# Expert-table phase: three gelu store buffers, gate products evacuated one bank at a time over three PSUM banks, and a later start for the gate steps

A Trainium2 kernel in raw Bass, reviewed for correctness before it was run.

## The reference

~~~python
import jax, jax.numpy as jnp
from jax import lax
import numpy as np
D_MODEL = 1024
BATCH = 1
SEQ = 512
DEPTH = 1
DEC_BATCH = 8
DEC_SEQ = 4
PAST_LEN = 4096
PAGE_SIZE = 128
D_MIX = D_MODEL
D_CONV = D_MIX // 2
CONV_GROUPS = 8
CONV_W = 3
D_MLSTM = D_MIX - D_CONV
MLSTM_HEADS = 4
MLSTM_DH = D_MLSTM // MLSTM_HEADS
MLSTM_CHUNK = 64
D_IN = 3 * D_CONV + 4 * D_MLSTM + 2 * MLSTM_HEADS
PEER_HEADS = 8
PEER_NKEYS = 128
PEER_NEXP = PEER_NKEYS * PEER_NKEYS
PEER_DKEY = 256
PEER_DHALF = PEER_DKEY // 2
PEER_TOPK = 16
PEER_BLOCK = 256
EPS = 1e-6
kernel_name = "hybrid_conv_mlstm_peer_adaln_step"
def group_rmsnorm(x, n_groups, g):
    shp = x.shape
    xf = x.astype(jnp.float32).reshape(shp[:-1] + (n_groups, shp[-1] // n_groups))
    y = xf * lax.rsqrt(jnp.mean(xf * xf, axis=-1, keepdims=True) + EPS)
    return (y.reshape(shp) * g).astype(x.dtype)
def rmsnorm(x, g):
    return group_rmsnorm(x, 1, g)
def mlstm_chunk(carry, inp):
    C, n, m = carry
    q, k, v, li, lf = inp
    L = q.shape[2]
    b = jnp.cumsum(lf, axis=-1)
    a = b + m[..., None]
    causal = jnp.tril(jnp.ones((L, L), dtype=bool))
    dmat = jnp.where(causal, b[..., :, None] - b[..., None, :] + li[..., None, :], -jnp.inf)
    mt = jnp.maximum(a, jnp.max(dmat, axis=-1))
    w_inter = jnp.exp(a - mt)
    s = jnp.einsum('bhtd,bhsd->bhts', q, k) * jnp.exp(dmat - mt[..., None])
    num = w_inter[..., None] * jnp.einsum('bhtk,bhkv->bhtv', q, C) + jnp.einsum('bhts,bhsv->bhtv', s, v)
    den = w_inter * jnp.einsum('bhtk,bhk->bht', q, n) + jnp.sum(s, axis=-1)
    h = num / jnp.maximum(jnp.abs(den), jnp.exp(-mt))[..., None]
    bl = b[..., -1]
    gl = bl[..., None] - b + li
    m_new = jnp.maximum(bl + m, jnp.max(gl, axis=-1))
    w_old = jnp.exp(bl + m - m_new)
    w_s = jnp.exp(gl - m_new[..., None])
    C_new = w_old[..., None, None] * C + jnp.einsum('bhs,bhsk,bhsv->bhkv', w_s, k, v)
    n_new = w_old[..., None] * n + jnp.einsum('bhs,bhsk->bhk', w_s, k)
    return (C_new, n_new, m_new), h
def mlstm_sequence(q, k, v, li, lf, state):
    L = q.shape[2]
    chunk = MLSTM_CHUNK if (L % MLSTM_CHUNK == 0) else L
    if chunk == L:
        return mlstm_chunk(state, (q, k, v, li, lf))
    nc = L // chunk
    def to_chunks(t):
        t = t.reshape(t.shape[:2] + (nc, chunk) + t.shape[3:])
        return jnp.moveaxis(t, 2, 0)
    xs = (to_chunks(q), to_chunks(k), to_chunks(v), to_chunks(li), to_chunks(lf))
    new_state, hs = lax.scan(mlstm_chunk, state, xs)
    hs = jnp.moveaxis(hs, 0, 2)
    return new_state, hs.reshape(hs.shape[:2] + (L, hs.shape[-1]))
def token_mixer(h, conv_state, C0, n0, m0, w_in, w_conv, b_i, b_f, g_conv, g_mlstm, w_out):
    bsz, L, _ = h.shape
    z = h @ w_in
    sizes = [D_CONV] * 3 + [D_MLSTM] * 4 + [MLSTM_HEADS] * 2
    splits = [int(s) for s in np.cumsum(sizes)[:-1]]
    xc, bg, cg, q, k, v, o, ig, fg = jnp.split(z, splits, axis=-1)
    u = cg * xc
    full = jnp.concatenate([conv_state.astype(u.dtype), u], axis=1)
    conv = w_conv[0] * full[:, 0:L]
    for j in range(1, CONV_W):
        conv = conv + w_conv[j] * full[:, j:j + L]
    y_conv = bg * conv
    new_conv = full[:, L:]
    def heads(t):
        return t.reshape(bsz, L, MLSTM_HEADS, MLSTM_DH).transpose(0, 2, 1, 3).astype(jnp.float32)
    qh = heads(q)
    kh = heads(k) * (MLSTM_DH ** -0.5)
    vh = heads(v)
    li = (ig + b_i).astype(jnp.float32).transpose(0, 2, 1)
    lf = jax.nn.log_sigmoid((fg + b_f).astype(jnp.float32)).transpose(0, 2, 1)
    state = (C0.astype(jnp.float32), n0.astype(jnp.float32), m0.astype(jnp.float32))
    (Cn, nn_, mn), hm = mlstm_sequence(qh, kh, vh, li, lf, state)
    hm = hm.transpose(0, 2, 1, 3).reshape(bsz, L, D_MLSTM)
    hm = jax.nn.sigmoid(o.astype(jnp.float32)) * hm
    y_m = group_rmsnorm(hm, MLSTM_HEADS, g_mlstm).astype(h.dtype)
    y = jnp.concatenate([group_rmsnorm(y_conv, CONV_GROUPS, g_conv), y_m], axis=-1) @ w_out
    return y, new_conv, Cn, nn_, mn
def peer(h, w_pq, sub_keys, u_tab, v_tab):
    bsz, L, D = h.shape
    T = bsz * L
    nb = -(-T // PEER_BLOCK)
    xf = jnp.pad(h.reshape(T, D), ((0, nb * PEER_BLOCK - T), (0, 0))).reshape(nb, PEER_BLOCK, D)
    def block(xb):
        q = (xb @ w_pq).reshape(PEER_BLOCK, PEER_HEADS, 2, PEER_DHALF).astype(jnp.float32)
        s = jnp.einsum('thpd,phnd->thpn', q, sub_keys.astype(jnp.float32))
        s1, i1 = lax.top_k(s[:, :, 0], PEER_TOPK)
        s2, i2 = lax.top_k(s[:, :, 1], PEER_TOPK)
        cand = (s1[..., :, None] + s2[..., None, :]).reshape(PEER_BLOCK, PEER_HEADS, PEER_TOPK * PEER_TOPK)
        cidx = (i1[..., :, None] * PEER_NKEYS + i2[..., None, :]).reshape(PEER_BLOCK, PEER_HEADS, PEER_TOPK * PEER_TOPK)
        top, pos = lax.top_k(cand, PEER_TOPK)
        eidx = jnp.take_along_axis(cidx, pos, axis=-1)
        gate = jax.nn.softmax(top, axis=-1)
        a = jnp.einsum('thkd,td->thk', u_tab[eidx], xb).astype(jnp.float32)
        act = (jax.nn.gelu(a) * gate).astype(xb.dtype)
        return jnp.einsum('thk,thkd->td', act, v_tab[eidx])
    out = lax.map(block, xf).reshape(nb * PEER_BLOCK, D)[:T]
    return out.reshape(bsz, L, D)
def run_stack(x, c, st_conv, st_C, st_n, st_m, w_mod, b_mod, g_mix, w_in, w_conv, b_i, b_f,
              g_conv, g_mlstm, w_out, g_ffn, w_pq, sub_keys, u_tab, v_tab, g_final):
    convs, Cs, ns, ms = [], [], [], []
    for l in range(DEPTH):
        mod = jax.nn.silu(c) @ w_mod[l] + b_mod[l]
        sh1, sc1, gt1, sh2, sc2, gt2 = jnp.split(mod[:, None, :], 6, axis=-1)
        h = rmsnorm(x, g_mix[l]) * (1 + sc1) + sh1
        mix, cv, Cn, nn_, mn = token_mixer(h, st_conv[l], st_C[l], st_n[l], st_m[l], w_in[l], w_conv[l],
                                         b_i[l], b_f[l], g_conv[l], g_mlstm[l], w_out[l])
        x = x + gt1 * mix
        h = rmsnorm(x, g_ffn[l]) * (1 + sc2) + sh2
        x = x + gt2 * peer(h, w_pq[l], sub_keys[l], u_tab[l], v_tab[l])
        convs.append(cv); Cs.append(Cn); ns.append(nn_); ms.append(mn)
    return rmsnorm(x, g_final), jnp.stack(convs), jnp.stack(Cs), jnp.stack(ns), jnp.stack(ms)
def setup_inputs(seed: int = 0) -> dict:
    key = jax.random.key(seed)
    ks = jax.random.split(key, 32)
    nrm = jax.random.normal
    f32 = jnp.float32
    D = D_MODEL
    return {
        "x_prompt": nrm(ks[0], (BATCH, SEQ, D), f32),
        "x_sample": nrm(ks[1], (DEC_BATCH, DEC_SEQ, D), f32),
        "c_prompt": nrm(ks[2], (BATCH, D), f32),
        "c_sample": nrm(ks[3], (DEC_BATCH, D), f32),
        "state_conv": 0.5 * nrm(ks[4], (DEPTH, DEC_BATCH, CONV_W - 1, D_CONV), f32),
        "state_mlstm_C": 0.1 * nrm(ks[5], (DEPTH, DEC_BATCH, MLSTM_HEADS, MLSTM_DH, MLSTM_DH), f32),
        "state_mlstm_n": 0.1 * nrm(ks[6], (DEPTH, DEC_BATCH, MLSTM_HEADS, MLSTM_DH), f32),
        "state_mlstm_m": 0.5 * nrm(ks[7], (DEPTH, DEC_BATCH, MLSTM_HEADS), f32),
        "w_mod": 0.5 * D ** -0.5 * nrm(ks[8], (DEPTH, D, 6 * D), f32),
        "b_mod": 0.02 * nrm(ks[9], (DEPTH, 6 * D), f32),
        "g_mix": 1.0 + 0.02 * nrm(ks[10], (DEPTH, D), f32),
        "w_in": D ** -0.5 * nrm(ks[11], (DEPTH, D, D_IN), f32),
        "w_conv": CONV_W ** -0.5 * nrm(ks[12], (DEPTH, CONV_W, D_CONV), f32),
        "b_i": 0.1 * nrm(ks[13], (DEPTH, MLSTM_HEADS), f32),
        "b_f": jnp.linspace(3.0, 6.0, MLSTM_HEADS, dtype=f32)[None, :] + 0.1 * nrm(ks[14], (DEPTH, MLSTM_HEADS), f32),
        "g_conv": 1.0 + 0.02 * nrm(ks[15], (DEPTH, D_CONV), f32),
        "g_mlstm": 1.0 + 0.02 * nrm(ks[16], (DEPTH, D_MLSTM), f32),
        "w_out": D_MIX ** -0.5 * nrm(ks[17], (DEPTH, D_MIX, D), f32),
        "g_ffn": 1.0 + 0.02 * nrm(ks[18], (DEPTH, D), f32),
        "w_pq": D ** -0.5 * nrm(ks[19], (DEPTH, D, PEER_HEADS * PEER_DKEY), f32),
        "sub_keys": PEER_DHALF ** -0.5 * nrm(ks[20], (DEPTH, 2, PEER_HEADS, PEER_NKEYS, PEER_DHALF), f32),
        "u_tab": D ** -0.5 * nrm(ks[21], (DEPTH, PEER_NEXP, D), f32),
        "v_tab": nrm(ks[22], (DEPTH, PEER_NEXP, D), f32),
        "g_final": 1.0 + 0.02 * nrm(ks[23], (D,), f32),
    }
def reference(x_prompt, x_sample, c_prompt, c_sample, state_conv, state_mlstm_C, state_mlstm_n, state_mlstm_m,
              w_mod, b_mod, g_mix, w_in, w_conv, b_i, b_f, g_conv, g_mlstm, w_out, g_ffn, w_pq, sub_keys,
              u_tab, v_tab, g_final):
    weights = (w_mod, b_mod, g_mix, w_in, w_conv, b_i, b_f, g_conv, g_mlstm, w_out, g_ffn, w_pq, sub_keys,
               u_tab, v_tab, g_final)
    bp = x_prompt.shape[0]
    z_conv = jnp.zeros((DEPTH, bp, CONV_W - 1, D_CONV), x_prompt.dtype)
    z_C = jnp.zeros((DEPTH, bp, MLSTM_HEADS, MLSTM_DH, MLSTM_DH), jnp.float32)
    z_n = jnp.zeros((DEPTH, bp, MLSTM_HEADS, MLSTM_DH), jnp.float32)
    z_m = jnp.zeros((DEPTH, bp, MLSTM_HEADS), jnp.float32)
    y_prompt, conv_p, C_p, n_p, m_p = run_stack(x_prompt, c_prompt, z_conv, z_C, z_n, z_m, *weights)
    y_sample, conv_s, C_s, n_s, m_s = run_stack(x_sample, c_sample, state_conv, state_mlstm_C, state_mlstm_n,
                                                state_mlstm_m, *weights)
    return (y_prompt, y_sample, conv_p, C_p, n_p, m_p, conv_s, C_s, n_s, m_s)
_drawn_inputs = setup_inputs
def setup_inputs(seed=0):
    import zlib
    import numpy as np
    out = dict(_drawn_inputs(seed))
    spreads = {}
    factors = {'g_conv': 50.509, 'g_mlstm': 50.652, 'g_final': 25.113, 'g_ffn': 14.475}
    for name, (base, spread) in spreads.items():
        noise = np.random.default_rng([zlib.crc32(name.encode()), seed]).standard_normal(out[name].shape)
        drawn = base * np.exp(spread * noise) if base else spread * noise
        out[name] = __import__('jax').numpy.asarray(drawn.astype(out[name].dtype))
    for name, factor in factors.items():
        out[name] = (out[name] * factor).astype(out[name].dtype)
    return out
~~~

## The kernel before

This version passed the check below.

Parts that the change does not touch are left out, as marked.

~~~python
from contextlib import ExitStack
import concourse.bass as bass
from concourse import mybir
F32 = mybir.dt.float32
F32R = mybir.dt.float32r
U32 = mybir.dt.uint32
ALU = mybir.AluOpType
ACT = mybir.ActivationFunctionType
AXX = mybir.AxisListType.X
P = 128
D = 1024
KT = D // P
TP = 512
NB, NL = 8, 4
TS = NB * NL
T = TP + TS
HF = T // 2
NH = 4
DH = 128
DC = 512
CT = DC // P
NSEQ = 1 + NB
PH, PK = 8, 16
NKEY = 128
HP = 2 * PH
MODS = [4, 5, 6, 7, 0, 1, 2, 3] + list(range(8, 24))
NMA, NMS, NMOD = 8, 20, 24
PAIR_AFTER = {n: NMA + i for i, n in enumerate((1, 2, 3, 5, 6, 7, 9, 10, 11, 13, 14, 15))}
NQ, NC, NOUT, NPQ = 16, 12, KT, HP
U_CONV = 1 + NQ
U_OUT = U_CONV + NC
U_PQ = U_OUT + NOUT
NU = U_PQ + NPQ
RAW = 6
TABS = 4
GR = 32 + NH
LOWEST = -3.0e38
BIG = 1.0e30
EPS = 1e-6
VEC = {}
# ... lines 41 to 45 left out
NVEC = _at
EOFF = [0, 512, 896, 1152]
EW = 1280
NCH = NKEY
GRP = 8
NT = 2 * NCH
TD = T - P - TS
STILES = [TD, 0, 128, 256]
NST = len(STILES)
RAGGED = 16 + 15 * 8
TB = 32
NTB = TD // TB
STEP_TOK = TB // 4
NSTEP = TD // STEP_TOK
SPL = 4
UG = 6
PB = P * TS // P
NDOT = P + PB
NIT = 2 * NDOT
L2_DOTS = 8
N_SHUF = 46
G_FIRST, G_SPAN = 47, 64
N_GELU = NCH + 2
N_FOLD = NCH + 40
AFTER_T, AFTER_S, AFTER_D, AFTER_ST = ([17, 21, 24, 27], [18, 22, 25, 28], [19, None, None, None], [20, 23, 26, None])
def weight_stream():
    order = [("mod", m, u) for m in range(NMA) for u in range(2)] + [("unit", 0, 0)]
    for n in range(1, U_CONV):
        order.append(("unit", n, 0))
        if n in PAIR_AFTER:
            order += [("mod", PAIR_AFTER[n], 0), ("mod", PAIR_AFTER[n], 1)]
    order += [("unit", n, 0) for n in range(U_CONV, U_PQ + 1)]
    order += [("mod", m, u) for m in range(NMS, NMOD) for u in range(2)]
    return order + [("unit", n, 0) for n in range(U_PQ + 1, NU)]
STREAM = weight_stream()
AT_MOD = {(i, u): p for p, (kind, i, u) in enumerate(STREAM) if kind == "mod"}
AT_UNIT = {i: p for p, (kind, i, u) in enumerate(STREAM) if kind == "unit"}
N_YT = NCH + 121
S_YX = 122
def gate_steps(n):
    return [st for st in range(NSTEP) if G_FIRST + st * G_SPAN // NSTEP == n]
def sparse_until(n):
    if n < NCH:
        return min(NDOT, PB + 2 * NSTEP + 3 * (n - G_FIRST - G_SPAN))
    return NDOT + max(0, min(NDOT, (n - N_GELU) * 10 // 7))
def item_time(q):
    if q < PB:
        return 12 + q
    if q < PB + 2 * NSTEP:
        return G_FIRST + (q - PB) // 2 * G_SPAN // NSTEP
    if q < NDOT:
        return G_FIRST + G_SPAN + (q - PB - 2 * NSTEP) // 3
    return N_GELU + (q - NDOT) * 7 // 10
def gathers(m):
    return [q for q in range(NIT) if max(item_time(q) - 1, 10) == m]
def build(nc, a, o):
    with ExitStack() as ctx:
        base, top = 17408, 229344
        ctx.enter_context(nc.sbuf_tensor("arena", [P, (top - 16512) // 4 - 8], F32))
# ... lines 105 to 131 left out
        cT = keep("cT", [P, KT, NSEQ])
        pos_sq = pos[0]
        sq = keep("sq", [P, 2, T])
        rs = keep("rs", [P, T])
# ... lines 136 to 138 left out
        MIX_AT = R0
        RAW_AT = R0 + 23392
        WS_AT = RAW_AT + RAW * 4096
        TAB_AT = R0
        SPL_AT = TAB_AT + 32768
        H_AT = SPL_AT + 32768
        Z_AT = H_AT + 34816
        C_AT = Z_AT + 34816
        TAIL = C_AT + 17408 + 8224 + 768
# ... lines 148 to 213 left out
        mrow = at("mrow", [NSEQ, 2, 2 * P], Z_AT)
        mrow2 = at("mrow2", [2 * NSEQ, 2, 2 * P], pos_sq)
        mHi = at("mHi", [P, 2, 2, KT, P], C_AT, F32R)
        mLo = at("mLo", [P, 2, KT, P], C_AT + 16384, F32R)
        sc = at("sc", [P, NST, HP, NKEY], Z_AT)
        sc_b = at("sc_b", [P, 4, NKEY], Z_AT + 32768)
        q_b = at("q_b", [P, 2, P], Z_AT + 34816)
        h_b = at("h_b", [P, 2, KT, P], SPL_AT + 16384, F32R)
        qT = at("qT", [P, 2, T], Z_AT + 40960)
        m16 = at("m16", [P, NST, HP, PK], Z_AT + 45312)
        m16_b = at("m16_b", [P, 4, PK], Z_AT + 49408)
        ix = at("ix", [P, NST, HP, PK], Z_AT + 50432, mybir.dt.uint16)
        ix_b = at("ix_b", [P, 4, PK], Z_AT + 52480, mybir.dt.uint16)
        keys = at("keys", [P, HP, NKEY], Z_AT + 53024)
        tHi = at("tHi", [P, SPL, KT, P], TAB_AT, F32R)
        tLo = at("tLo", [P, SPL, KT, P], TAB_AT + 16384, F32R)
        ug = at("ug", [P, UG, D], SPL_AT)
        ga = at("ga", [P, 2, TD], SPL_AT + 24576)
        idx12 = at("idx12", [P, 2, TD], SPL_AT + 27648)
        a_s = at("a_s", [P, NDOT], SPL_AT + 30720)
        act_s = at("act_s", [P, NDOT], SPL_AT + 31360)
        eidx = at("eidx", [P, NDOT], SPL_AT + 32000, U32)
        tab = at("tab", [P, TABS, KT, P], TAIL)
        identR = at("identR", [P, P], TAIL + 16384, F32R)
        fold = at("fold", [P, TS], SPL_AT + 32640)
        zp = [Z_AT]
        def peer(name, shape, dt=F32):
            n = 4
            for q in shape[1:]:
                n *= q
            t = at(name, shape, zp[0], dt)
            zp[0] += -(-n // 32) * 32
            assert zp[0] <= C_AT + 26400, name
# ... lines 247 to 256 left out
        ssum = peer("ssum", [P, NST * PH + 2])
        best = at("best", [P, 3, NST, PH * PK], pos_sq)
        best_b = at("best_b", [P, 3, PB], pos_sq + 3 * NST * PH * PK * 4)
        zp[0] = Z_AT
        stage = peer("stage", [P, 2, NKEY, TB])
        oh2 = peer("oh2", [P, 2, STEP_TOK, P])
        w1 = peer("w1", [P, 2, STEP_TOK, P])
        oh1 = at("oh1", [P, STEP_TOK, P], pos_sq + 1024)
        zp[0] = Z_AT
        actHi0 = peer("actHi0", [P, GRP, TD], F32R)
        actLo0 = peer("actLo0", [P, GRP, TD], F32R)
        gt = peer("gt", [P, 2, NTB, 4, TB])
        gin = peer("gin", [P, 4, TD])
        actHi = [actHi0, at("actHi1", [P, GRP, TD], H_AT, F32R)]
        actLo = [actLo0, at("actLo1", [P, GRP, TD], H_AT + 12288, F32R)]
        ysm = at("ysm", [P, KT, TS], H_AT + 26624)
        y_b = peer("y_b", [P, D])
        assert zp[0] - 4 * D >= Z_AT + KT * T * 4
        yo = at("yo", [P, KT, T], Z_AT)
        ga_dram = nc.dram_tensor("gelu_scratch", (NCH, P, TD), F32, kind="Internal").ap()
        gt_dram = nc.dram_tensor("gate_scratch", (NCH // 4, P, NTB, 4 * TB), F32, kind="Internal").ap()
        ps = ctx.enter_context(nc.psum_tensor("ps", [P, 8, 512], F32))
        def pair(n):
            s = 0 if U_CONV <= n < U_OUT else 2 * (n % 2)
            return ps[:, s:s + 2, 0:HF]
        def bcast_pair(i):
            s = 2 * i if i < 2 else 4 + 2 * (i % 2)
            return ps[:, s:s + 2, 0:HF]
        flat = ps[:].rearrange("p b n -> p (b n)")
        h_rows = flat[:, 2 * 512:4 * 512]
        g_cols = flat[:, 6 * 512:6 * 512 + TD]
        iota_p = flat[:, 7 * 512:7 * 512 + P]
        y_rows = h_rows
        def late_bank(n):
            return (0, 1, 6, 7)[n % 4]
        def sem(name):
            return ctx.enter_context(nc.semaphore(name))
        s_vec = sem("small_inputs_landed")
        s_cond = sem("conditions_landed")
        s_x = sem("x_landed")
        s_const = sem("constants_ready")
        s_raw = [sem(f"raw_landed{i}") for i in range(RAW)]
        s_silu = sem("silu_ready")
        s_sq = sem("square_ready")
        s_ssq = sem("square_added")
        s_nrm = sem("square_sum_done")
        s_rms = sem("rms_ready")
# ... lines 304 to 368 left out
        s_yb = sem("partial_sample_rows_copied")
        s_fold = sem("sample_rows_folded")
        s_ysum = sem("sample_rows_added")
        s_hb = sem("sample_h_repeated")
        s_yrow = sem("sparse_rows_copied")
        s_yT = sem("sparse_rows_transposed")
        s_top = sem("retrieved_scores_ready")
        s_gexp = sem("retrieved_exps_ready")
        s_best = sem("retrieved_ready")
        s_bestT = sem("retrieved_transposed")
        s_tab = [sem(f"table_landed{i}") for i in range(TABS)]
        s_thi = sem("table_hi_ready")
        s_tlo = sem("table_lo_ready")
        s_prod = sem("table_product_done")
        s_gelu = sem("gelu_ready")
        s_gas = [sem(f"gelu_stored{i}") for i in range(2)]
        s_oh = sem("one_hots_ready")
        s_gmm = sem("gate_product_done")
        s_gev = sem("gate_evacuated")
        s_gst2 = sem("gate_block_stored")
        s_gin = [sem(f"gelu_landed{i}") for i in range(4)]
        s_gt = [sem(f"gates_landed{i}") for i in range(2)]
        s_gcp = sem("gelu_copied")
        s_a32 = sem("act_ready")
        s_ahi = sem("act_hi_ready")
        s_alo = sem("act_lo_ready")
        s_flush = sem("product_added")
        s_yo = sem("y_ready")
        s_dch = sem("vector_chain")
        s_pch = sem("pool_chain")
        s_ach = sem("scalar_chain")
# ... lines 400 to 413 left out
        def over(ap, n):
            return ap.unsqueeze(len(ap.shape)).broadcast_to(list(ap.shape) + [n])
        block = ctx.enter_context(nc.Block())
        @block.sync
        def _(sp):
# ... lines 419 to 459 left out
            sp.dma_start(keys[:], a["keys"]).then_inc(s_key, 16)
            for q in range(AT_UNIT[U_PQ], len(STREAM)):
                load(q)
            def table(n):
                if n >= TABS:
                    sp.wait_ge(s_tlo, n - TABS + 1)
                sp.dma_start(tab[:, n % TABS], a["tab"][n].rearrange("p (k e) -> p k e", k=KT)).then_inc(s_tab[n % TABS], 16)
            def gelu_back(c):
                if c >= 4:
                    sp.wait_ge(s_gcp, c - 3)
                sp.dma_start(gin[:, c % 4], ga_dram[c]).then_inc(s_gin[c % 4], 16)
            def gates_back(q):
                if q >= 2:
                    sp.wait_ge(s_alo, 4 * (q - 1))
                sp.dma_start(gt[:, q % 2], gt_dram[q].rearrange("p b (c t) -> p b c t", c=4)).then_inc(s_gt[q % 2], 16)
            sp.wait_ge(s_out, 160)
            for n in range(NCH - 4):
                table(n)
            sp.wait_ge(s_gst2, 16 * (NTB + 1))
            for b in range(2):
                sp.wait_ge(s_gas[b], 16 * 8)
            gates_back(0)
            for c in range(4):
                gelu_back(c)
            for n in range(NCH - 4, NCH + 4):
                table(n)
                gelu_back(n - NCH + 8)
                if n == NCH - 2:
                    gates_back(1)
            for b in range(2):
                sp.wait_ge(s_gas[b], 16 * 65)
            gates_back(2)
            gates_back(3)
            for n in range(NCH + 4, NT):
                table(n)
                c = n - NCH + 8
                if c < NCH:
                    gelu_back(c)
                    if c % 4 == 3 and c // 4 + 1 < NCH // 4:
                        gates_back(c // 4 + 1)
            for k in range(KT):
                sp.wait_ge(s_yo, k + 1)
                sp.dma_start(o["y"][:, k], yo[:, k]).then_inc(s_out, 16)
            sp.wait_ge(s_out, 16 * (10 + KT))
        @block.gpsimd
        def _(pool):
# ... lines 506 to 509 left out
            pool.memset(bmask[:], 1.0)
            pool.iota(iota[:], [[1, P]], base=0, channel_multiplier=0, allow_small_or_imprecise_dtypes=True)
            pool.memset(bsel[:], 1.0)
            pool.memset(id2[:], 0.0)
# ... lines 514 to 563 left out
        def _(pe):
            mm = nc.tensor.matmul
            def square_sum(r):
                pe.wait_ge(s_ssq, KT * (r + 1))
                for h in range(2):
                    last = mm(ps[:, 4 + h, 0:HF], ones[:], rs[:, h * HF:(h + 1) * HF], start=True, stop=True)
                last.then_inc(s_nrm, 1)
            def unit(n, free, made=None):
# ... lines 572 to 574 left out
                for k in range(KT):
# ... lines 576 to 578 left out
                    for w, x, first, end in ((lo, hHi, k == 0, False), (hi, hHi, False, False),
                                             (hi, hLo, False, k == KT - 1)):
                        for h in range(2):
                            last = mm(pair(n)[:, h], w, x[:, k, h * HF:(h + 1) * HF], start=first, stop=end)
                last.then_inc(s_pj, 1)
            def mod_bank(m):
# ... lines 585 to 587 left out
            def mod_rows(m):
# ... lines 589 to 596 left out
                for k in range(KT):
                    last = mm(ps[0:NSEQ, mod_bank(m), 0:2 * P], cT[:, k, :], raw[:, p:p + 2, k, :], start=(k == 0), stop=(k == KT - 1))
                last.then_inc(s_modp, 1)
            def mod_rows_split(m):
# ... lines 601 to 658 left out
            for h in range(NH):
# ... lines 660 to 668 left out
                nc.tensor.transpose(ps[0:TS, 2, P:2 * P], zv[:, h, TP:T], ident[:]).then_inc(s_tok, 1)
                mm(ps[:, 6, :], sel[:, h, :], row_m[:, 0:TP], start=True, stop=True)
                mm(ps[:, 5, 320:320 + TS], sel[:, h, :], row_m[:, TP:T], start=True, stop=True).then_inc(s_bc, 1)
                conv_unit(AFTER_T[h])
                pe.wait_ge(s_tokc, h + 1)
                pe.wait_ge(s_er, h + 1)
                for i, (b, c) in enumerate(((3, 0), (4, 0), (5, 0), (4, 384))):
                    mm(ps[:, b, c:c + TP - i * P], zk[:, h, i * P:(i + 1) * P], zq[:, h, i * P:TP], start=True, stop=True)
                mm(ps[0:TS, 5, 256:256 + TS], zk[:, h, TP:T], zq[:, h, TP:T], start=True, stop=True).then_inc(s_sp, 1)
                if h:
                    pe.wait_ge(s_ev, AFTER_T[h] + 1)
# ... lines 680 to 683 left out
                for i in range(NH):
                    mm(ps[:, 6, i * P:TP], vtok[:, i, :], er[:, EOFF[i]:EOFF[i] + TP - i * P],
                       start=(i == 0), stop=(i == NH - 1))
                pe.wait_ge(s_c0, 16 * (h + 1))
                pe.wait_ge(s_qn, 1)
                for b in range(NB):
                    mm(ps[:, 2, 256 + b * NL:256 + (b + 1) * NL], csb[:, b, :], qwi[:, h, b * NL:(b + 1) * NL],
                       start=(b == 0), stop=False)
                mm(ps[:, 2, 256:256 + TS], vtok[0:TS, NH, :], er[0:TS, EW:EW + TS], start=False, stop=True).then_inc(s_num, 1)
                if h == 0:
                    pe.wait_ge(s_mods, 1)
                for i in range(NH):
                    mm(ps[0:GR, 7, i * P:TP], dsel[:, h, :], er[:, EOFF[i]:EOFF[i] + TP - i * P],
                       start=(h == 0 and i == 0), stop=(h == NH - 1 and i == NH - 1))
                mm(ps[0:GR, 5, 288:288 + TS], dsel[:, h, :], qn[:, h, :], start=True, stop=False)
                mm(ps[0:GR, 5, 288:288 + TS], dsel[0:TS, h, :], er[0:TS, EW:EW + TS], start=False, stop=True).then_inc(s_den, 1)
                conv_unit(AFTER_D[h])
                pe.wait_ge(s_vw, h + 1)
                pe.wait_ge(s_hm, h + 1)
                for i in range(NH):
                    mm(ps[:, 2, 0:DH + 1], ktok[:, i, :], vw[:, i, :], start=(i == 0), stop=(i == NH - 1))
                mm(ps[:, 2, 136:136 + NB], ktok[0:TS, NH, :], wsm[:], start=True, stop=True)
                for i, b in enumerate((3, 4)):
                    last = mm(ps[:, b, :], ktok[0:TS, NH, :], vsm[:, 4 * i:4 * i + 4, :], start=True, stop=True)
                last.then_inc(s_stp, 1)
                conv_unit(AFTER_ST[h])
# ... lines 710 to 713 left out
            for i in range(CT + NH):
# ... lines 715 to 717 left out
                for x in (grHi, grLo):
                    for h in range(2):
                        last = mm(bcast_pair(i)[:, h], bselr[rows, i % 4, :], x[rows, h * HF:(h + 1) * HF],
                                  start=(x is grHi), stop=(x is grLo))
                last.then_inc(s_gbc, 1)
# ... lines 723 to 736 left out
            def key_scores(j):
# ... lines 738 to 742 left out
                b = 4 + 2 * (j % 2)
                for i, t0 in enumerate(STILES):
                    mm(ps[:, b, i * P:(i + 1) * P], qT[:, j % 2, t0:t0 + P], keys[:, j, :], start=True, stop=True)
                mm(ps[:, b + 1, 0:P], q_b[:, j % 2], keys[:, j, :], start=True, stop=True).then_inc(s_scp, 1)
            for j in range(HP):
                query(j)
# ... lines 749 to 753 left out
            def sparse_h(parts):
                for k in range(KT):
                    for i in range(2):
                        last = mm(h_rows[:, k * P:(k + 1) * P], parts[i][:, k], identR[:], start=(i == 0), stop=(i == 1))
                last.then_inc(s_hr, 1)
            def product(n, hi_in, lo_in, bank):
                pe.wait_ge(s_tlo, n + 1)
                for k in range(KT):
                    hi, lo = tHi[:, n % SPL, k, :], tLo[:, n % SPL, k, :]
                    for w, x, first, end in ((lo, hi_in, k == 0, False), (hi, hi_in, False, False),
                                             (hi, lo_in, False, k == KT - 1)):
                        last = mm(ps[:, bank, 0:TD], w, x[:, k, 0:TD], start=first, stop=end)
                last.then_inc(s_prod, 1)
            def gate_product(st):
                pe.wait_ge(s_oh, st + 1)
                if st:
                    pe.wait_ge(s_gev, st)
                for t in range(STEP_TOK):
                    out = ps[:, 4 + t // 4, t % 4 * P:(t % 4 + 1) * P]
                    last = mm(out, oh2[:, st % 2, t, :], w1[:, st % 2, t, :], start=True, stop=True)
                last.then_inc(s_gmm, 1)
            for n in range(NCH):
                pe.wait_ge(s_gelu, n + 1)
                product(n, hHi, hLo, n % 2)
                if n == 3:
                    pe.wait_ge(s_idr, 1)
                    pe.wait_ge(s_hb, 1)
                    sparse_h((h_b[:, 0], h_b[:, 1]))
                if n == N_SHUF:
                    pe.wait_ge(s_best, 1)
                    for q in range(3):
                        for i in range(1, NST):
                            last = nc.tensor.transpose(ps[:, 4 + q, (i - 1) * P:i * P], best[:, q, i, :], ident[:])
                    last.then_inc(s_bestT, 1)
                    pe.wait_ge(s_item, PB)
                    sparse_h((hHi[:, :, TD:TP], hLo[:, :, TD:TP]))
                for st in gate_steps(n):
                    gate_product(st)
            pe.wait_ge(s_gelu, NCH + 2)
            for n in range(NCH, NT):
                g = (n - NCH) // GRP
# ... lines 795 to 801 left out
                if n == N_FOLD:
                    pe.wait_ge(s_yb, 1)
                    pe.wait_ge(s_flush, n - NCH - 1)
                    for k in range(KT):
                        last = mm(ps[:, late_bank(n + 2), k * TS:(k + 1) * TS], y_b[:, k * P:(k + 1) * P], fold[:],
                                  start=True, stop=True)
                    last.then_inc(s_fold, 1)
                if n == N_YT:
# ... lines 810 to 815 left out
        def _(act):
# ... lines 817 to 838 left out
            def h_hi(r, k):
                act.wait_ge(s_xn, KT * r + k + 1)
                f(hHi[:, k, 0:TP], hf[:, k, 0:TP], ACT.Identity, bias=mod[:, 3 * r * KT + k, 0:1]).then_inc(s_hhi, 1)
            def evacuate(n, out, func=ACT.Identity, scale=1.0):
                act.wait_ge(s_pj, n + 1)
                f(out.rearrange("p (h t) -> p h t", h=2), pair(n), func, scale=scale).then_inc(s_ev, 1)
            act.sem_inc(s_gelu, 2)
            act.wait_ge(s_cond, 16)
            f(cT[:], cT[:], ACT.Silu).then_inc(s_silu, 1)
            def mod_rows_out(m):
# ... lines 849 to 852 left out
                b = m % 2 if m < NMA else 4 + m % 2 if m < NMS else 6
                f(rows[:, m % 2], ps[0:n, b, 0:2 * P], ACT.Identity).then_inc(s_modr, 1)
            def mod_hi(m):
                if m >= NMS:
# ... lines 857 to 885 left out
            for n in range(1, U_CONV):
                kind, i = (n - 1) // 4, (n - 1) % 4
                evacuate(n, dest[kind][:, i], ACT.Sigmoid if kind == 3 else ACT.Identity, DH ** -0.5 if kind == 1 else 1.0)
                hi_part(n + 2)
                if n in PAIR_AFTER:
# ... lines 891 to 901 left out
                if n == 14:
                    act.wait_ge(s_col, 1)
                    f(wib[:].rearrange("p h c -> p (h c)"), ps[:, 6, 0:NH * (TS + NB)], ACT.Identity)
                    rows = ps[:, 6, 160:200].rearrange("p (w i h) -> p w i h", w=2, h=NH)
                    f(rcol[:, :, 0:NH, :], rows[:, :, 0:NH, :], ACT.Identity)
                    f(rcol[0:TS, :, NH, :], rows[0:TS, :, NH, :], ACT.Identity).then_inc(s_colc, 1)
            def conv_out(n):
                if n is None:
                    return
                i, kind = (n - U_CONV) // 3, (n - U_CONV) % 3
                if kind == 1:
                    act.wait_ge(s_pj, n + 1)
                    f(up[:, i, 2:2 + HF], ps[:, 0, 0:HF], ACT.Identity)
                    f(up[:, i, 2 + HF:2 + TP], ps[:, 1, 0:TP - HF], ACT.Identity)
                    f(us[:, i, :, 2:2 + NL], ps[:, 1, TP - HF:HF].rearrange("p (b l) -> p b l", l=NL),
                      ACT.Identity).then_inc(s_ev, 1)
                else:
                    evacuate(n, (xc if kind == 0 else bg)[:, i])
# ... lines 920 to 927 left out
            for h in range(NH):
                act.wait_ge(s_tok, h + 1)
                if h:
                    act.wait_ge(s_stp, h)
                f(ktok[:, 0:NH, :], ps[:, 3, :].rearrange("p (i d) -> p i d", i=NH), ACT.Identity)
                f(vtok[:, 0:NH, :], ps[:, 4, :].rearrange("p (i d) -> p i d", i=NH), ACT.Identity)
                f(ktok[0:TS, NH, :], ps[0:TS, 2, 0:P], ACT.Identity)
                f(vtok[0:TS, NH, :], ps[0:TS, 2, P:2 * P], ACT.Identity).then_inc(s_tokc, 1)
                if h:
                    group_squares(h - 1)
# ... lines 938 to 967 left out
            for k in range(KT):
                h_hi(1, k)
                if k == 1:
                    mod_rows_out(NMS + 2)
                if k == 5:
                    mod_rows_out(NMS + 3)
            hi_part(U_PQ + 1)
            def t_hi(n):
                act.wait_ge(s_tab[n % TABS], 16 * (n // TABS + 1))
                nc.scalar.copy(tHi[:, n % SPL], tab[:, n % TABS]).then_inc(s_thi, 1)
            def gelu_copy(c):
                act.wait_ge(s_gin[c % 4], 16 * (c // 4 + 1))
                if c >= 2:
                    act.wait_ge(s_alo, c - 1)
                elif c == 0:
                    act.wait_ge(s_gev, NSTEP)
                nc.scalar.copy(ps[:, 4 + c % 2, 0:TD], gin[:, c % 4]).then_inc(s_gcp, 1)
            def act_hi(c):
                act.wait_ge(s_a32, c + 1)
                nc.scalar.copy(actHi[c // GRP % 2][:, c % GRP], ps[:, 4 + c % 2, 0:TD]).then_inc(s_ahi, 1)
            def scores_out(j):
                act.wait_ge(s_scp, j + 1)
                b, g = 4 + 2 * (j % 2), TS * (j // 2 % 4)
                f(sc[:, :, j, :], ps[:, b, :].rearrange("p (i n) -> p i n", i=NST), ACT.Identity)
                f(sc_b[g:g + TS, j // 8 * 2 + j % 2, :], ps[g:g + TS, b + 1, 0:P], ACT.Identity).then_inc(s_sc, 1)
            for j in range(HP):
                act.wait_ge(s_pj, U_PQ + j + 1)
                rows = pair(U_PQ + j)
                f(q_b[:, j % 2].rearrange("p (g t) -> p g t", g=4), rows[:, 1, HF - TS:HF].unsqueeze(1).broadcast_to([P, 4, TS]),
                  ACT.Identity)
                evacuate(U_PQ + j, qT[:, j % 2])
                hi_part(U_PQ + j + 2)
                if j:
                    scores_out(j - 1)
                if j == HP - 2:
                    act.wait_ge(s_wlo, NU)
                    act.wait_ge(s_out, 160)
                    t_hi(0)
            t_hi(1)
            scores_out(HP - 1)
            act.wait_ge(s_pj, NU)
            for i, x in enumerate((hHi, hLo)):
                last = nc.scalar.copy(h_b[:, i].rearrange("p k (g t) -> p k g t", g=4),
                                      x[:, :, TP:T].unsqueeze(2).broadcast_to([P, KT, 4, TS]))
            last.then_inc(s_hb, 1)
            t_hi(2)
            act.sem_inc(s_gas[0], 16)
            act.sem_inc(s_gas[1], 16)
            act.sem_inc(s_gst2, 16)
            for n in range(NCH):
                act.wait_ge(s_prod, n + 1)
                act.wait_ge(s_gas[n % 2], 16 * (n // 2 + 1))
                f(ga[:, n % 2], ps[:, n % 2, 0:TD], ACT.Gelu_apprx_tanh).then_inc(s_gelu, 1)
                t_hi(n + 3)
                act.wait_ge(s_gelu, n + 3)
                act.dma_start(ga_dram[n], ga[:, n % 2]).then_inc(s_gas[n % 2], 16)
                if n == N_SHUF - 2:
                    act.wait_ge(s_top, NST + 1)
                    f(best_b[:, 0], best_b[:, 0], ACT.Exp)
                    f(best[:, 0], best[:, 0], ACT.Exp).then_inc(s_gexp, 1)
                for st in gate_steps(n):
                    b, j = st // 4, st % 4
                    act.wait_ge(s_gmm, st + 1)
                    f(stage[:, b % 2, :, STEP_TOK * j:STEP_TOK * (j + 1)].rearrange("p c t -> p t c"),
                      ps[:, 4:6, :].rearrange("p b (t c) -> p (b t) c", c=P), ACT.Identity).then_inc(s_gev, 1)
                    if j == 3:
                        act.wait_ge(s_gev, st + 1)
                        act.wait_ge(s_gst2, 16 * (b + 1))
                        act.dma_start(gt_dram[:, :, b, :].rearrange("q p (c t) -> p q c t", c=4),
                                      stage[:, b % 2].rearrange("p (q c) t -> p q c t", c=4)).then_inc(s_gst2, 16)
                if n >= NCH - GRP:
                    c = n - NCH + GRP
                    if c == 0:
                        gelu_copy(0)
                    gelu_copy(c + 1)
                    act_hi(c)
            for n in range(NCH, NT):
                act.wait_ge(s_prod, n)
                if n + 2 < NT and n > NCH:
                    t_hi(n + 2)
                c = n - NCH + GRP
                if c + 1 < NCH:
# ... lines 1050 to 1052 left out
                if n == N_GELU:
                    act.wait_ge(s_as, 1)
                    f(act_s[:], a_s[:], ACT.Gelu_apprx_tanh).then_inc(s_ag, 1)
                if n == N_GELU + 1:
                    f(idle[:, 1:2], eps[:], ACT.Sqrt)
# ... lines 1058 to 1061 left out
        def _(v):
# ... lines 1063 to 1288 left out
            def sparse(until):
                while items[0] < until:
# ... lines 1291 to 1297 left out
                    if q == NDOT + PB:
                        v.wait_ge(s_item, q)
                        link(nc.vector.tensor_copy(y_b[:], y_rows))
                        v.sem_inc(s_yb, 1)
                    (dot if q < NDOT else row_add)(q)
                    items[0] = q + 1
                    if q == NDOT - 1:
                        v.wait_ge(s_item, NDOT)
                        v.sem_inc(s_as, 1)
            v.wait_ge(s_modt, NMOD)
            mod_part(5 * KT, 6 * KT, 7, 0)
            v.sem_inc(s_mods, 1)
            nc.vector.tensor_copy(identR[:], ident[:]).then_inc(s_idr, 1)
            def top16(m, x, s_):
                for i in range(len(s_)):
                    last = nc.vector.max(m[i][:, 0:8], s_[i])
                link(last)
                for i in range(len(s_)):
                    nc.vector.max_index(x[i][:, 0:8], m[i][:, 0:8], s_[i])
                    last = nc.vector.match_replace(s_[i], m[i][:, 0:8], s_[i], LOWEST)
                link(last)
                for i in range(len(s_)):
                    last = nc.vector.max(m[i][:, 8:16], s_[i])
                link(last)
                for i in range(len(s_)):
                    last = nc.vector.max_index(x[i][:, 8:16], m[i][:, 8:16], s_[i])
                return last
# ... lines 1325 to 1385 left out
            where = [best_b[:, 1], best_b[:, 2]]
            retrieve(2, m16_b[:], ix_b[:], best_b[:, 0], where, lambda part: None)
            indices(eidx[:, 0:PB], where)
            for i in range(NST):
                where = [best[:, 1, i, :], best[:, 2, i, :]]
                retrieve(PH, m16[:, i], ix[:, i], best[:, 0, i, :], where, lambda part: sparse(L2_DOTS * i + part))
                if i == 0:
                    indices(eidx[:, PB:], where)
# ... lines 1394 to 1397 left out
            nc.vector.tensor_reduce(ssum[:, 0:NST * PH], w_, AXX, ALU.add)
            link(nc.vector.tensor_reduce(ssum[:, NST * PH:], w_b, AXX, ALU.add))
            link(nc.vector.reciprocal(ssum[:], ssum[:]))
            tt(w_b, w_b, over(ssum[:, NST * PH:], PK), ALU.mult)
            tt(w_, w_, over(ssum[:, 0:NST * PH], PK), ALU.mult).then_inc(s_best, 1)
            v.wait_ge(s_bestT, 1)
            for q in range(2):
                nc.vector.tensor_copy(idx12[:, q], ps[:, 5 + q, 0:TD])
            link(nc.vector.tensor_copy(oh1[:, 0:4, :], ps[:, 4, :].rearrange("p (t c) -> p t c", c=P)))
            nc.vector.tensor_copy(iota_p, iota[:])
            link(nc.vector.tensor_copy(g_cols[:], oh1[:, 0:3, :].rearrange("p t c -> p (t c)")))
            def one_hots(st):
                at_ = slice(STEP_TOK * st, STEP_TOK * (st + 1))
                keys_ = iota_p.unsqueeze(1).broadcast_to([P, STEP_TOK, P])
                if st >= 2:
                    v.wait_ge(s_gmm, st - 1)
                tt(oh2[:, st % 2], keys_, over(idx12[:, 1, at_], P), ALU.is_equal)
                if st:
                    v.wait_ge(s_oh, st)
                link(tt(oh1[:], keys_, over(idx12[:, 0, at_], P), ALU.is_equal))
                tt(w1[:, st % 2], oh1[:], over(g_cols[:, at_], P), ALU.mult).then_inc(s_oh, 1)
            for st in range(NSTEP):
                one_hots(st)
                sparse(PB + 2 * (st + 1))
            def act_32(c):
                v.wait_ge(s_gcp, c + 1)
                v.wait_ge(s_gt[c // 4 % 2], 16 * (c // 8 + 1))
                a32 = ps[:, 4 + c % 2, 0:TD].rearrange("p (b t) -> p b t", t=TB)
                tt(a32, a32,
                   gt[:, c // 4 % 2, :, c % 4, :], ALU.mult).then_inc(s_a32, 1)
            def act_lo(c):
                v.wait_ge(s_ahi, c + 1)
                g, k = c // GRP % 2, c % GRP
                tt(actLo[g][:, k], ps[:, 4 + c % 2, 0:TD], actHi[g][:, k].bitcast(F32), ALU.subtract).then_inc(s_alo, 1)
            sparse(NDOT)
            v.wait_ge(s_gev, NSTEP)
            for c in range(GRP):
                act_32(c)
                act_lo(c)
            def flush(s):
                k = s % KT
                v.wait_ge(s_prod, NCH + s + 1)
                if s >= KT:
                    v.wait_ge(s_flush, s - KT + 1)
                stt(xT[:, k, 0:TD], ps[:, late_bank(s), 0:TD], mod[:, 5 * KT + k, 0:1], xT[:, k, 0:TD],
                    ALU.mult, ALU.add).then_inc(s_flush, 1)
            def sparse_out(k):
                return stt(xT[:, k, TD:TP], y_rows[:, k * P:(k + 1) * P], mod[:, 5 * KT + k, 0:1], xT[:, k, TD:TP], ALU.mult, ALU.add)
            def samples_out():
                v.wait_ge(s_fold, 1)
                b = late_bank(N_FOLD + 2)
                link(tt(smp(ysm[:]), smp(ps[:, b, 0:KT * TS].rearrange("p (k t) -> p k t", t=TS)),
                        over(mod[:, 5 * KT:6 * KT, 1:NSEQ], NL), ALU.mult))
                v.sem_inc(s_ysum, 1)
                return tt(xT[:, :, TP:T], xT[:, :, TP:T], ysm[:], ALU.add)
            for s in range(NCH):
# ... lines 1454 to 1472 left out
            v.wait_ge(s_flush, NCH)
            v.sem_inc(s_x1, KT)
            for k in range(KT):
                add_square(2, k)
# ... lines 1477 to 1480 left out
def kernel(**inputs):
# ... lines 1482 to 1516 left out
    a = {k: nc.dram_tensor("in_" + k, v.shape, mybir.dt.from_np(v.dtype), kind="ExternalInput").ap() for k, v in arrays.items()}
    o = {k: nc.dram_tensor("out_" + k, s, F32, kind="ExternalOutput").ap() for k, s in outs.items()}
# ... lines 1519 to 1530 left out
~~~

## The change

The change loosens the coupling between TensorE, ScalarE and the stores while the gates and gelus are produced. The gelu staging tile `ga` gains a third buffer, so a store has longer to land before its buffer is reused. Each gate step is split into two four-token parts that rotate over `GATE_BANKS = (4, 5, 7)`, so the next part can be multiplied while the previous one is evacuated. `iota_p` moves into the free columns of bank 6 to release bank 7. The retrieval shuffle and the gate steps start five products later, giving VectorE more time to finish the top-k work.

~~~diff
--- before.py
+++ after.py
@@ -62,11 +62,12 @@
 PB = P * TS // P
 NDOT = P + PB
 NIT = 2 * NDOT
 L2_DOTS = 8
-N_SHUF = 46
-G_FIRST, G_SPAN = 47, 64
+N_SHUF = 51
+G_FIRST, G_SPAN = 52, 64
 N_GELU = NCH + 2
+GATE_BANKS = (4, 5, 7)
 N_FOLD = NCH + 40
 AFTER_T, AFTER_S, AFTER_D, AFTER_ST = ([17, 21, 24, 27], [18, 22, 25, 28], [19, None, None, None], [20, 23, 26, None])
 def weight_stream():
     order = [("mod", m, u) for m in range(NMA) for u in range(2)] + [("unit", 0, 0)]
@@ -227,9 +228,9 @@
         keys = at("keys", [P, HP, NKEY], Z_AT + 53024)
         tHi = at("tHi", [P, SPL, KT, P], TAB_AT, F32R)
         tLo = at("tLo", [P, SPL, KT, P], TAB_AT + 16384, F32R)
         ug = at("ug", [P, UG, D], SPL_AT)
-        ga = at("ga", [P, 2, TD], SPL_AT + 24576)
+        ga = [at(f"ga{i}", [P, TD], (SPL_AT + 24576, SPL_AT + 24576 + 4 * TD, pos_sq + 6528)[i]) for i in range(3)]
         idx12 = at("idx12", [P, 2, TD], SPL_AT + 27648)
         a_s = at("a_s", [P, NDOT], SPL_AT + 30720)
         act_s = at("act_s", [P, NDOT], SPL_AT + 31360)
         eidx = at("eidx", [P, NDOT], SPL_AT + 32000, U32)
@@ -284,9 +285,9 @@
             return ps[:, s:s + 2, 0:HF]
         flat = ps[:].rearrange("p b n -> p (b n)")
         h_rows = flat[:, 2 * 512:4 * 512]
         g_cols = flat[:, 6 * 512:6 * 512 + TD]
-        iota_p = flat[:, 7 * 512:7 * 512 + P]
+        iota_p = flat[:, 6 * 512 + TD:7 * 512]
         y_rows = h_rows
         def late_bank(n):
             return (0, 1, 6, 7)[n % 4]
         def sem(name):
@@ -380,9 +381,9 @@
         s_thi = sem("table_hi_ready")
         s_tlo = sem("table_lo_ready")
         s_prod = sem("table_product_done")
         s_gelu = sem("gelu_ready")
-        s_gas = [sem(f"gelu_stored{i}") for i in range(2)]
+        s_gas = [sem(f"gelu_stored{i}") for i in range(3)]
         s_oh = sem("one_hots_ready")
         s_gmm = sem("gate_product_done")
         s_gev = sem("gate_evacuated")
         s_gst2 = sem("gate_block_stored")
@@ -475,20 +476,20 @@
             sp.wait_ge(s_out, 160)
             for n in range(NCH - 4):
                 table(n)
             sp.wait_ge(s_gst2, 16 * (NTB + 1))
-            for b in range(2):
-                sp.wait_ge(s_gas[b], 16 * 8)
+            for b in range(3):
+                sp.wait_ge(s_gas[b], 16 * 5)
             gates_back(0)
             for c in range(4):
                 gelu_back(c)
             for n in range(NCH - 4, NCH + 4):
                 table(n)
                 gelu_back(n - NCH + 8)
                 if n == NCH - 2:
                     gates_back(1)
-            for b in range(2):
-                sp.wait_ge(s_gas[b], 16 * 65)
+            for b in range(3):
+                sp.wait_ge(s_gas[b], 16 * len(range(b, NCH, 3)))
             gates_back(2)
             gates_back(3)
             for n in range(NCH + 4, NT):
                 table(n)
@@ -765,14 +766,16 @@
                         last = mm(ps[:, bank, 0:TD], w, x[:, k, 0:TD], start=first, stop=end)
                 last.then_inc(s_prod, 1)
             def gate_product(st):
                 pe.wait_ge(s_oh, st + 1)
-                if st:
-                    pe.wait_ge(s_gev, st)
-                for t in range(STEP_TOK):
-                    out = ps[:, 4 + t // 4, t % 4 * P:(t % 4 + 1) * P]
-                    last = mm(out, oh2[:, st % 2, t, :], w1[:, st % 2, t, :], start=True, stop=True)
-                last.then_inc(s_gmm, 1)
+                for part in range(2):
+                    i = 2 * st + part
+                    if i >= len(GATE_BANKS):
+                        pe.wait_ge(s_gev, i - len(GATE_BANKS) + 1)
+                    for t in range(4):
+                        last = mm(ps[:, GATE_BANKS[i % 3], t * P:(t + 1) * P], oh2[:, st % 2, 4 * part + t, :],
+                                  w1[:, st % 2, 4 * part + t, :], start=True, stop=True)
+                    last.then_inc(s_gmm, 1)
             for n in range(NCH):
                 pe.wait_ge(s_gelu, n + 1)
                 product(n, hHi, hLo, n % 2)
                 if n == 3:
@@ -979,9 +982,9 @@
                 act.wait_ge(s_gin[c % 4], 16 * (c // 4 + 1))
                 if c >= 2:
                     act.wait_ge(s_alo, c - 1)
                 elif c == 0:
-                    act.wait_ge(s_gev, NSTEP)
+                    act.wait_ge(s_gev, 2 * NSTEP)
                 nc.scalar.copy(ps[:, 4 + c % 2, 0:TD], gin[:, c % 4]).then_inc(s_gcp, 1)
             def act_hi(c):
                 act.wait_ge(s_a32, c + 1)
                 nc.scalar.copy(actHi[c // GRP % 2][:, c % GRP], ps[:, 4 + c % 2, 0:TD]).then_inc(s_ahi, 1)
@@ -1010,29 +1013,30 @@
                 last = nc.scalar.copy(h_b[:, i].rearrange("p k (g t) -> p k g t", g=4),
                                       x[:, :, TP:T].unsqueeze(2).broadcast_to([P, KT, 4, TS]))
             last.then_inc(s_hb, 1)
             t_hi(2)
-            act.sem_inc(s_gas[0], 16)
-            act.sem_inc(s_gas[1], 16)
             act.sem_inc(s_gst2, 16)
             for n in range(NCH):
                 act.wait_ge(s_prod, n + 1)
-                act.wait_ge(s_gas[n % 2], 16 * (n // 2 + 1))
-                f(ga[:, n % 2], ps[:, n % 2, 0:TD], ACT.Gelu_apprx_tanh).then_inc(s_gelu, 1)
+                if n >= 3:
+                    act.wait_ge(s_gas[n % 3], 16 * (n // 3))
+                f(ga[n % 3][:], ps[:, n % 2, 0:TD], ACT.Gelu_apprx_tanh).then_inc(s_gelu, 1)
                 t_hi(n + 3)
                 act.wait_ge(s_gelu, n + 3)
-                act.dma_start(ga_dram[n], ga[:, n % 2]).then_inc(s_gas[n % 2], 16)
+                act.dma_start(ga_dram[n], ga[n % 3][:]).then_inc(s_gas[n % 3], 16)
                 if n == N_SHUF - 2:
                     act.wait_ge(s_top, NST + 1)
                     f(best_b[:, 0], best_b[:, 0], ACT.Exp)
                     f(best[:, 0], best[:, 0], ACT.Exp).then_inc(s_gexp, 1)
                 for st in gate_steps(n):
                     b, j = st // 4, st % 4
-                    act.wait_ge(s_gmm, st + 1)
-                    f(stage[:, b % 2, :, STEP_TOK * j:STEP_TOK * (j + 1)].rearrange("p c t -> p t c"),
-                      ps[:, 4:6, :].rearrange("p b (t c) -> p (b t) c", c=P), ACT.Identity).then_inc(s_gev, 1)
+                    for part in range(2):
+                        i, t0 = 2 * st + part, STEP_TOK * j + 4 * part
+                        act.wait_ge(s_gmm, i + 1)
+                        f(stage[:, b % 2, :, t0:t0 + 4].rearrange("p c t -> p t c"),
+                          ps[:, GATE_BANKS[i % 3], :].rearrange("p (t c) -> p t c", c=P), ACT.Identity).then_inc(s_gev, 1)
                     if j == 3:
-                        act.wait_ge(s_gev, st + 1)
+                        act.wait_ge(s_gev, 2 * (st + 1))
                         act.wait_ge(s_gst2, 16 * (b + 1))
                         act.dma_start(gt_dram[:, :, b, :].rearrange("q p (c t) -> p q c t", c=4),
                                       stage[:, b % 2].rearrange("p (q c) t -> p q c t", c=4)).then_inc(s_gst2, 16)
                 if n >= NCH - GRP:
@@ -1409,9 +1413,9 @@
             def one_hots(st):
                 at_ = slice(STEP_TOK * st, STEP_TOK * (st + 1))
                 keys_ = iota_p.unsqueeze(1).broadcast_to([P, STEP_TOK, P])
                 if st >= 2:
-                    v.wait_ge(s_gmm, st - 1)
+                    v.wait_ge(s_gmm, 2 * (st - 1))
                 tt(oh2[:, st % 2], keys_, over(idx12[:, 1, at_], P), ALU.is_equal)
                 if st:
                     v.wait_ge(s_oh, st)
                 link(tt(oh1[:], keys_, over(idx12[:, 0, at_], P), ALU.is_equal))
@@ -1429,9 +1433,9 @@
                 v.wait_ge(s_ahi, c + 1)
                 g, k = c // GRP % 2, c % GRP
                 tt(actLo[g][:, k], ps[:, 4 + c % 2, 0:TD], actHi[g][:, k].bitcast(F32), ALU.subtract).then_inc(s_alo, 1)
             sparse(NDOT)
-            v.wait_ge(s_gev, NSTEP)
+            v.wait_ge(s_gev, 2 * NSTEP)
             for c in range(GRP):
                 act_32(c)
                 act_lo(c)
             def flush(s):
~~~

## The check

The check is the build for the chip, then a run in the instruction-level simulator with its race detector on. The run must end, and the outputs must be finite and agree with the reference within bounds. The ways it can end:

A. it passes
B. a data race: two accesses to the same memory (SBUF, PSUM or DRAM) that nothing orders, a PSUM bank conflict among them
C. a semaphore race: a wait that different increments can meet, or an increment or clear that is not ordered with a wait and can change what the wait sees
D. deadlock or hang: instructions wait on each other for ever, whether the build finds the cycle, the simulator stops, or the run times out
E. NaN or inf turns up in an output or on the way
F. wrong values: finite, but they differ from the reference by more than the check allows
G. a read of memory that was never written or still holds another tile's data, or an access out of bounds
H. the build refuses the kernel: no space, an operand or instruction that the hardware rules do not allow, or a check of the builder such as low-precision accumulation
I. the chip stops the program with an error

## The review, before the run

**Gate banks.** Part `i` writes bank `GATE_BANKS[i % 3]` after `s_gev >= i - 2`, so part `i - 3`, the previous user of that bank, has been evacuated. There are 96 increments of both `s_gmm` and `s_gev`. The final waits are `2 * NSTEP = 96`, and the block-store wait `2 * (st + 1)` matches. Safe.

**One-hots.** `oh2` and `w1` are rewritten after `s_gmm >= 2 * (st - 1)`, when both parts of step `st - 2` are done. Safe.

**Bank 6 and bank 7.** `g_cols` takes columns 0:384 and `iota_p` takes 384:512. Both are touched only by VectorE in this phase, and both are written after the linked copies that drain the transposes. Bank 7 was last read by `scores_out`, which is ordered before the gate products through `s_sc` and `s_oh`. The late products reuse banks 6 and 7 after `s_gev`, `s_a32` and `s_alo`. Safe in the lines shown.

**Stage.** The slice is `[P, 4, 128]` on both sides. The store of block `b` waits for block `b - 1`, so a half of `stage` is free before it is rewritten.

**`ga` and `s_gas`.** Reuse at `n` waits `16 * (n // 3)`, which is exactly the earlier stores of that buffer. The totals are 43, 43 and 42, as `len(range(b, NCH, 3))` gives. The early wait of five stores per buffer covers chunks 0 to 14, and only 0 to 11 are read before the full wait. Safe.

**`ga[2]` address.** `pos_sq + 6528` is the first byte after `best_b` and after `rs`. What lives there is not shown, so some doubt remains about an overlap.

**The shifted schedule deserves the least trust.** `item_time` depends on `G_FIRST + G_SPAN`, which moves from 111 to 116. The last dots, q = 158 and 159, now have `item_time` 116 + 10 = 126. `gathers` therefore puts them at m = 125, where before they sat at m = 120.

VectorE runs `sparse(NDOT)`, all 160 dots, before the first `act_32(0)`. ScalarE at n = 120 (`n >= NCH - GRP`) calls `act_hi(0)`, which waits `s_a32 >= 1`. By then `t_hi(n + 3)` has issued only up to `t_hi(123)`; `t_hi(124)` belongs to n = 121, behind that wait.

The producer of `s_tlo` is not shown. It appears nowhere in the ScalarE table loop or the VectorE gate loop, so it must be GpSimd. The gathers are indirect, and the Trainium skill's page "DMA: Bandwidth & Descriptors" assigns indirect DMAs to GPSIMD, so they share that stream. If the stream does the low part of table m and issues `gathers(m)` in the same trip, then m = 125 lies behind the low part of table 124, whichever comes first inside the trip. That low part needs `t_hi(124)`.

This closes a cycle:
- ScalarE at n = 120 waits for `act_32(0)`.
- VectorE waits for dot 158.
- That dot waits for a gather at m = 125.
- GpSimd waits for `t_hi(124)`.
- `t_hi(124)` is ScalarE's n = 121.

With the old constants the last gather was at m = 120, whose table was split at ScalarE's n = 117, so there was slack of three tables. The shift of five uses it up. Only a GpSimd loop that issues gathers at least two trips further ahead would escape.

**Other waits under the shift.** `Exp` runs at n = 49 and the PE waits for `s_best` at n = 51, after needing only gelu 49. The last gate step is at n = 114, before `gelu_copy(0)` at 120. The sync queue's `s_gst2` wait follows `table(123)`, and `table(124)` is not needed earlier. Safe.

**Numerics.** The arithmetic is unchanged. The split alters neither the products nor their order within an accumulation.

Chances: A 19%, B 7%, C 1%, D 66%, E 1%, F 3%, G 2%, H 1%, I 0%.

Forecast: D

## The result

The version deadlocked.

~~~text
DeadlockException: Deadlock detected!
simulate(): machine quiescent with 12 timeline(s) still parked — deadlock:
  core 0 I-10513: parked on SemWait { wait: SyncWait { sync_type: semaphore, id: 202, ant_name: Some("gelu_ready"), wait_mode: sem_ge_imm, wait_value: Some(124), wait_reg: None }, receive_overhead_ns: 12 }
  core 0 I-15753: parked on SemWait { wait: SyncWait { sync_type: semaphore, id: 217, ant_name: Some("act_ready"), wait_mode: sem_ge_imm, wait_value: Some(1), wait_reg: None }, receive_overhead_ns: 8 }
  core 0 I-15755: parked on DeviceAcquire { device: Engine { engine: Activation, component: WAIT_STAGE }, role: OTHER, parts: DeviceParts { mask: 65535, mode: 0 } }
  core 0 I-18737: parked on SemWait { wait: SyncWait { sync_type: semaphore, id: 181, ant_name: Some("expert_row_landed5"), wait_mode: sem_ge_imm, wait_value: Some(416), wait_reg: None }, receive_overhead_ns: 7 }
  core 0 I-18739: parked on DeviceAcquire { device: Engine { engine: DVE, component: WAIT_STAGE }, role: OTHER, parts: DeviceParts { mask: 65535, mode: 0 } }
  core 0 I-18741: parked on DeviceAcquire { device: Engine { engine: DVE, component: WAIT_STAGE }, role: OTHER, parts: DeviceParts { mask: 65535, mode: 0 } }
  core 0 I-18743: parked on DeviceAcquire { device: Engine { engine: DVE, component: WAIT_STAGE }, role: OTHER, parts: DeviceParts { mask: 65535, mode: 0 } }
  core 0 I-18745: parked on DeviceAcquire { device: Engine { engine: DVE, component: WAIT_STAGE }, role: OTHER, parts: DeviceParts { mask: 65535, mode: 0 } }
  core 0 I-18747: parked on DeviceAcquire { device: Engine { engine: DVE, component: WAIT_STAGE }, role: OTHER, parts: DeviceParts { mask: 65535, mode: 0 } }
  core 0 I-2321: parked on SemWait { wait: SyncWait { sync_type: semaphore, id: 199, ant_name: Some("table_hi_ready"), wait_mode: sem_ge_imm, wait_value: Some(125), wait_reg: None }, receive_overhead_ns: 35 }
  core 0 I-2324: parked on DeviceAcquire { device: Engine { engine: Pool, component: WAIT_STAGE }, role: OTHER, parts: DeviceParts { mask: 65535, mode: 0 } }
  core 0 I-662: parked on SemWait { wait: SyncWait { sync_type: semaphore, id: 216, ant_name: Some("gelu_copied"), wait_mode: sem_ge_imm, wait_value: Some(3), wait_reg: None }, receive_overhead_ns: 0 }
  Core 0: ACT waits for DVE, DVE waits for PL, PL waits for ACT.
  Core 0: ACT is stuck at I-15753 (TensorCopy, kernel.py:990): act_ready (Sem217) is 0 and must be >= 1. DVE I-18751 (TensorTensor, kernel.py:1430) would add 1, but comes 7 instructions after I-18737, where DVE is stuck; 127 more instructions would add to it.
[cut]
~~~

## The repair

A later version passed the same check. Against the failing version:

~~~diff
--- before.py
+++ after.py
@@ -1427,23 +1427,25 @@
                 v.wait_ge(s_gcp, c + 1)
                 v.wait_ge(s_gt[c // 4 % 2], 16 * (c // 8 + 1))
                 a32 = ps[:, 4 + c % 2, 0:TD].rearrange("p (b t) -> p b t", t=TB)
                 tt(a32, a32,
                    gt[:, c // 4 % 2, :, c % 4, :], ALU.mult).then_inc(s_a32, 1)
             def act_lo(c):
                 v.wait_ge(s_ahi, c + 1)
                 g, k = c // GRP % 2, c % GRP
                 tt(actLo[g][:, k], ps[:, 4 + c % 2, 0:TD], actHi[g][:, k].bitcast(F32), ALU.subtract).then_inc(s_alo, 1)
-            sparse(NDOT)
+            sparse(sparse_until(NCH - GRP))
             v.wait_ge(s_gev, 2 * NSTEP)
             for c in range(GRP):
                 act_32(c)
                 act_lo(c)
+                sparse(sparse_until(NCH - GRP + c))
+            sparse(NDOT)
             def flush(s):
                 k = s % KT
                 v.wait_ge(s_prod, NCH + s + 1)
                 if s >= KT:
                     v.wait_ge(s_flush, s - KT + 1)
                 stt(xT[:, k, 0:TD], ps[:, late_bank(s), 0:TD], mod[:, 5 * KT + k, 0:1], xT[:, k, 0:TD],
                     ALU.mult, ALU.add).then_inc(s_flush, 1)
             def sparse_out(k):
                 return stt(xT[:, k, TD:TP], y_rows[:, k * P:(k + 1) * P], mod[:, 5 * KT + k, 0:1], xT[:, k, TD:TP], ALU.mult, ALU.add)
~~~

## Which parts matter

Each of these was run through the same check:

- only the part of the repair at lines 1436 to 1436 (from `sparse(NDOT)`) of the failing version: deadlocked, as before
- only the part of the repair at lines 1441 to 1441 (from `def flush(s):`) of the failing version: deadlocked, as before

## Why

The cause is the shift of `G_FIRST` from 47 to 52, with `G_SPAN` still 64, against an unchanged `sparse(NDOT)` in VectorE's stream. The first places the last gathers in time. The second makes VectorE finish all 160 dots before `act_32(0)`.

**Arithmetic.** For q from 128 to 159, `item_time(q)` is `G_FIRST + G_SPAN + (q - 128) // 3`, and `gathers(m)` puts the item at `m = item_time - 1`. Before the change the last dots, 158 and 159, fell at m = 120. Now dots 152 to 154 fall at 123, dots 155 to 157 at 124, and 158 and 159 at 125.

**The cycle, in code order:**
- ScalarE, trip n = 120: it runs `t_hi(123)`, then `gelu_copy(0)` and `gelu_copy(1)`, then `act_hi(0)`, which waits for `s_a32 >= 1`. `t_hi(124)` comes later, in trip n = 121.
- VectorE: `sparse(NDOT)` comes before the loop whose first call is `act_32(0)`. It is stuck on `expert_row_landed5` >= 416. With six slots and 16 per landing, 416 = 16 × 26 is the 26th use of slot 5, which is q = 155.
- GpSimd: it is stuck on `table_hi_ready` >= 125, the count that `t_hi(124)` brings. The gather for dot 155 lies behind that wait.

So ScalarE waits for `act_32(0)`, which follows dot 155. Dot 155 waits for its gather, and the gather waits for `t_hi(124)`, which follows `act_hi(0)`. The tool says the same: "ACT waits for DVE, DVE waits for PL, PL waits for ACT."

The other stuck engines are consequences. TensorE at n = 123 needs `gelu_ready` >= 124. Two increments are preset, so that is the gelu of n = 121. Sync is at `gelu_back(6)`, which needs a third gelu copy.

**The repair.** `sparse(sparse_until(NCH - GRP))` stops at 128 + 3 × 4 = 140 dots. The last of these, 139, is gathered at m = 118, whose table ScalarE split at n = 115.

After each `act_lo(c)` the new call goes on to `sparse_until(120 + c)`. Its last dot has a gather at m = 118 + c. For c up to 6, ScalarE stopped at `act_hi(c + 1)` has already passed `t_hi(124 + c)`, so this cycle cannot form; after c = 7 no `act_32` of this loop follows. This cures the order rather than silencing the check.

At c = 7 the formula gives min(160, 161) = 160, so the trailing `sparse(NDOT)` does nothing with these constants.

**Which parts.** Both are needed. With only the additions after `act_lo(c)`, `sparse(NDOT)` still comes first, the inner calls find nothing left, and the old cycle stands.

With only the first line changed, the version also deadlocked. The likely reason is that dots 140 and up then come after the whole `act_32` loop. GpSimd's gather 146, at m = 121, would need slot 2 back from dot 140, so later tables would not be split. That slot wait and the tool text of that run are not printed, so this is an inference.

The third `ga` buffer, the three gate banks and the moved `iota_p` have nothing to do with it. They stand unchanged in the version that passed.

By the same arithmetic a `G_FIRST` of at most 50 would keep the last gather at m = 123 or earlier (not run).

## On a chip

The same cycle would hang a chip, because it lies in the engines' instruction order and semaphore waits, not in a checker rule. The Trainium skill's page "Debugging Trainium Hangs" names an unsatisfiable set of semaphore waits as a cause of hangs. No chip run is shown.

## The review in hindsight

The review was right, and the deciding step was "The shifted schedule deserves the least trust". It recomputed `item_time` with the new `G_FIRST`, found the last gathers at m = 125, and compared that with the last table ScalarE splits before `act_hi(0)`, which is 123. It then closed the cycle through `sparse(NDOT)` standing ahead of `act_32(0)`. The tool reports the same three engines.

One detail is off. "VectorE waits for dot 158" names the first dot that is stuck whichever way the GpSimd trip is ordered. The run stopped earlier, at dot 155 with its gather at m = 124. So the low part of table 124 holds back the gathers of m = 124, a point the review could not settle from the printed lines. Dots 155 to 157 were already past the limit of 123 if the low part comes first, and saying so would have made the forecast more exact.

## What to carry to other kernels

When a schedule constant moves, recompute the latest trip of every item that depends on it, and compare it with how far each engine on the chain can get before it must wait. A "finish everything" call such as `sparse(NDOT)` turns a soft schedule into a hard order, so check that nothing it needs lies behind the work that follows it. Deferring such work can also deadlock: the run with only the first line of the repair did, probably for the reason inferred above. Here the repair interleaved the work with the loop, so check both directions.
